# A change to a kernel

A Trainium2 kernel in Tile for eight cores. Each change is traced through the code before it is run; then its result is given, and at the end why.

## The reference

~~~python
import jax, jax.numpy as jnp
from jax import lax
import numpy as np
D_MODEL = 1024
BATCH = 1
SEQ = 1024
DEPTH = 1
N_META = 16
ROPE_THETA = 10000.0
EPS = 1e-6
BLOCK_Q = 128
MLA_HEADS = 8
MLA_Q_RANK = 256
MLA_KV_RANK = 128
MLA_NOPE_DIM = 64
MLA_ROPE_DIM = 32
MLA_QK_DIM = MLA_NOPE_DIM + MLA_ROPE_DIM
MLA_V_DIM = 64
DSA_HEADS = 8
DSA_HEAD_DIM = 64
IDX_HEADS = 8
IDX_DIM = 64
TOPK_MAX = 256
MIX_WIDTH = MLA_HEADS * MLA_V_DIM + DSA_HEADS * DSA_HEAD_DIM
IN_SIZES = (MLA_Q_RANK, MLA_KV_RANK, MLA_ROPE_DIM,
            DSA_HEADS * DSA_HEAD_DIM, DSA_HEADS * DSA_HEAD_DIM, DSA_HEADS * DSA_HEAD_DIM,
            IDX_HEADS * IDX_DIM, IDX_DIM, IDX_HEADS)
C_IN = sum(IN_SIZES)
D_FF_RAW = -(-8 * D_MODEL // 3)
D_FF = -(-D_FF_RAW // 256) * 256
kernel_name = 'hybrid_mla_dsa_meta_layer'
def rmsnorm(x, g):
    x32 = x.astype(jnp.float32)
    y = x32 * lax.rsqrt(jnp.mean(x32 * x32, axis=-1, keepdims=True) + EPS)
    return (y * g.astype(jnp.float32)).astype(x.dtype)
def rope(x, pos):
    half = x.shape[-1] // 2
    inv = jnp.power(ROPE_THETA, -jnp.arange(half, dtype=jnp.float32) / half)
    ang = pos.astype(jnp.float32)[:, None] * inv[None, :]
    cos = jnp.cos(ang)[:, None, :]
    sin = jnp.sin(ang)[:, None, :]
    x32 = x.astype(jnp.float32)
    x1, x2 = x32[..., :half], x32[..., half:]
    return jnp.concatenate([x1 * cos - x2 * sin, x2 * cos + x1 * sin], axis=-1).astype(x.dtype)
def to_blocks(a):
    b, tp = a.shape[0], a.shape[1]
    return a.reshape((b, tp // BLOCK_Q, BLOCK_Q) + a.shape[2:]).swapaxes(0, 1)
def from_blocks(a):
    a = a.swapaxes(0, 1)
    return a.reshape((a.shape[0], a.shape[1] * a.shape[2]) + a.shape[3:])
def causal_block_attention(q, k, v):
    tp = q.shape[1]
    scale = q.shape[-1] ** -0.5
    kpos = jnp.arange(tp)
    def one_block(args):
        qb, blk = args
        qpos = blk * BLOCK_Q + jnp.arange(BLOCK_Q)
        s = jnp.einsum('bqhd,bkhd->bhqk', qb, k, preferred_element_type=jnp.float32) * scale
        s = jnp.where((kpos[None, :] <= qpos[:, None])[None, None], s, -jnp.inf)
        p = jax.nn.softmax(s, axis=-1).astype(v.dtype)
        return jnp.einsum('bhqk,bkhd->bqhd', p, v)
    out = lax.map(one_block, (to_blocks(q), jnp.arange(tp // BLOCK_Q)))
    return from_blocks(out)
def indexed_sparse_attention(q, k, v, q_idx, k_idx, w_idx, topk):
    tp = q.shape[1]
    scale = q.shape[-1] ** -0.5
    idx_scale = IDX_DIM ** -0.5
    kpos = jnp.arange(tp)
    def one_block(args):
        qb, qib, wib, blk = args
        qpos = blk * BLOCK_Q + jnp.arange(BLOCK_Q)
        causal = kpos[None, :] <= qpos[:, None]
        logits = jnp.einsum('bqhd,bkd->bqhk', qib, k_idx, preferred_element_type=jnp.float32) * idx_scale
        score = jnp.einsum('bqh,bqhk->bqk', wib.astype(jnp.float32), jax.nn.relu(logits))
        score = jnp.where(causal[None], score, -jnp.inf)
        _, sel = lax.top_k(score, topk)
        valid = sel <= qpos[None, :, None]
        k_sel = jax.vmap(lambda kb, ib: kb[ib])(k, sel)
        v_sel = jax.vmap(lambda vb, ib: vb[ib])(v, sel)
        s = jnp.einsum('bqhd,bqkhd->bhqk', qb, k_sel, preferred_element_type=jnp.float32) * scale
        s = jnp.where(valid[:, None], s, -jnp.inf)
        p = jax.nn.softmax(s, axis=-1).astype(v.dtype)
        return jnp.einsum('bhqk,bqkhd->bqhd', p, v_sel)
    out = lax.map(one_block, (to_blocks(q), to_blocks(q_idx), to_blocks(w_idx), jnp.arange(tp // BLOCK_Q)))
    return from_blocks(out)
def hybrid_mixer(u, pos, topk, w_in, q_norm_g, w_uq, kv_norm_g, w_ukv, w_o):
    b, tp, _ = u.shape
    proj = u @ w_in
    splits = [int(v) for v in np.cumsum(IN_SIZES)[:-1]]
    c_q, c_kv, k_r, q_s, k_s, v_s, q_i, k_i, w_i = jnp.split(proj, splits, axis=-1)
    q = (rmsnorm(c_q, q_norm_g) @ w_uq).reshape(b, tp, MLA_HEADS, MLA_QK_DIM)
    q_mla = jnp.concatenate([q[..., :MLA_NOPE_DIM], rope(q[..., MLA_NOPE_DIM:], pos)], axis=-1)
    kv = (rmsnorm(c_kv, kv_norm_g) @ w_ukv).reshape(b, tp, MLA_HEADS, MLA_NOPE_DIM + MLA_V_DIM)
    k_rope = rope(k_r[:, :, None, :], pos)
    k_mla = jnp.concatenate([kv[..., :MLA_NOPE_DIM],
                             jnp.broadcast_to(k_rope, (b, tp, MLA_HEADS, MLA_ROPE_DIM))], axis=-1)
    v_mla = kv[..., MLA_NOPE_DIM:]
    o_mla = causal_block_attention(q_mla, k_mla, v_mla)
    q_s = rope(q_s.reshape(b, tp, DSA_HEADS, DSA_HEAD_DIM), pos)
    k_s = rope(k_s.reshape(b, tp, DSA_HEADS, DSA_HEAD_DIM), pos)
    v_s = v_s.reshape(b, tp, DSA_HEADS, DSA_HEAD_DIM)
    q_i = rope(q_i.reshape(b, tp, IDX_HEADS, IDX_DIM), pos)
    k_i = rope(k_i[:, :, None, :], pos)[:, :, 0, :]
    w_i = w_i * (IDX_HEADS ** -0.5)
    o_dsa = indexed_sparse_attention(q_s, k_s, v_s, q_i, k_i, w_i, topk)
    o = jnp.concatenate([o_mla.reshape(b, tp, MLA_HEADS * MLA_V_DIM),
                         o_dsa.reshape(b, tp, DSA_HEADS * DSA_HEAD_DIM)], axis=-1)
    return o @ w_o
def swiglu(u, w_gate, w_up, w_down):
    return (jax.nn.silu(u @ w_gate) * (u @ w_up)) @ w_down
def setup_float32(seed: int = 0) -> dict:
    key = jax.random.key(0)
    ks = jax.random.split(key, 16)
    f32 = jnp.float32
    def w(k, shape, fan_in):
        return jax.random.normal(k, shape, f32) * (fan_in ** -0.5)
    def g(k, shape):
        return 1.0 + 0.02 * jax.random.normal(k, shape, f32)
    return {
        'x': jax.random.normal(ks[0], (BATCH, SEQ, D_MODEL), f32),
        'meta_tokens': jax.random.normal(ks[1], (N_META, D_MODEL), f32),
        'attn_norm_g': g(ks[2], (DEPTH, D_MODEL)),
        'w_in': w(ks[3], (DEPTH, D_MODEL, C_IN), D_MODEL),
        'mla_q_norm_g': g(ks[4], (DEPTH, MLA_Q_RANK)),
        'w_uq': w(ks[5], (DEPTH, MLA_Q_RANK, MLA_HEADS * MLA_QK_DIM), MLA_Q_RANK),
        'mla_kv_norm_g': g(ks[6], (DEPTH, MLA_KV_RANK)),
        'w_ukv': w(ks[7], (DEPTH, MLA_KV_RANK, MLA_HEADS * (MLA_NOPE_DIM + MLA_V_DIM)), MLA_KV_RANK),
        'w_o': w(ks[8], (DEPTH, MIX_WIDTH, D_MODEL), MIX_WIDTH),
        'ffn_norm_g': g(ks[9], (DEPTH, D_MODEL)),
        'w_gate': w(ks[10], (DEPTH, D_MODEL, D_FF), D_MODEL),
        'w_up': w(ks[11], (DEPTH, D_MODEL, D_FF), D_MODEL),
        'w_down': w(ks[12], (DEPTH, D_FF, D_MODEL), D_FF),
        'final_norm_g': g(ks[13], (D_MODEL,)),
    }
def reference_float32(x, meta_tokens, attn_norm_g, w_in, mla_q_norm_g, w_uq, mla_kv_norm_g, w_ukv, w_o,
              ffn_norm_g, w_gate, w_up, w_down, final_norm_g):
    b, seq, _ = x.shape
    topk = min(TOPK_MAX, seq // 4)
    meta = jnp.broadcast_to(meta_tokens[None].astype(x.dtype), (b, N_META, D_MODEL))
    h = jnp.concatenate([meta, x], axis=1)
    t = h.shape[1]
    tp = -(-t // BLOCK_Q) * BLOCK_Q
    h = jnp.pad(h, ((0, 0), (0, tp - t), (0, 0)))
    pos = jnp.arange(tp, dtype=jnp.int32)
    for l in range(DEPTH):
        h = h + hybrid_mixer(rmsnorm(h, attn_norm_g[l]), pos, topk, w_in[l], mla_q_norm_g[l], w_uq[l],
                             mla_kv_norm_g[l], w_ukv[l], w_o[l])
        h = h + swiglu(rmsnorm(h, ffn_norm_g[l]), w_gate[l], w_up[l], w_down[l])
    h = rmsnorm(h, final_norm_g)
    return h[:, N_META:t]
_drawn_inputs = setup_float32
def setup_float32(seed=0):
    import zlib
    import numpy as np
    out = dict(_drawn_inputs(seed))
    spreads = {}
    factors = {'attn_norm_g': 5.028,
     'mla_q_norm_g': 8.0,
     'mla_kv_norm_g': 8.0,
     'ffn_norm_g': 3.887,
     'final_norm_g': 2.744}
    for name, (base, spread) in spreads.items():
        noise = np.random.default_rng([zlib.crc32(name.encode()), seed]).standard_normal(out[name].shape)
        drawn = base * np.exp(spread * noise) if base else spread * noise
        out[name] = __import__('jax').numpy.asarray(drawn.astype(out[name].dtype))
    for name, factor in factors.items():
        out[name] = (out[name] * factor).astype(out[name].dtype)
    return out
def setup_inputs():
    return {k: jnp.asarray(v).astype(jnp.bfloat16) for k, v in setup_float32(0).items()}
def reference(**inputs):
    out = reference_float32(**{k: v.astype(jnp.float32) for k, v in inputs.items()})
    return jax.tree.map(lambda v: v.astype(jnp.bfloat16), out)
~~~

## The kernel

This version passes the check below. Parts that the changes do not touch are left out, as marked.

~~~python
import ml_dtypes
import numpy as np
import concourse.bass as bass
from concourse import mybir
from concourse.libnrt import PhysicalAddress, get_dma_mask_from_physical, logical_to_physical_core_id
F32 = mybir.dt.float32
BF16 = mybir.dt.bfloat16
F16 = mybir.dt.float16
I32 = mybir.dt.int32
ALU = mybir.AluOpType
AF = mybir.ActivationFunctionType
AX = mybir.AxisListType
NEG = -1.0e30
EPS = 1e-6
NCORE = 8
NROUND = 11
def input_shard_spec():
    return {}
def _tables():
    def cs(pos, half):
        inv = np.power(np.float32(10000.0), -np.arange(half, dtype=np.float32) / np.float32(half)).astype(np.float32)
        ang = (pos.astype(np.float32)[:, None] * inv[None, :]).astype(np.float32).astype(np.float64)
        return np.cos(ang), np.sin(ang)
    def rows(pos):
        c, s = cs(pos, 32)
        c16, s16 = cs(pos, 16)
        return np.concatenate([c, c, -s, s, c16, c16, -s16, s16], axis=1)
# ... lines 28 to 37 left out
def kernel(tc, ins, outs):
    nc = tc.nc
    V, S, G, T, SY = nc.vector, nc.scalar, nc.gpsimd, nc.tensor, nc.sync
# ... lines 41 to 59 left out
    ):
        def f4(shape, dt=F32):
            return pf4.tile(shape, dt, name="f4", tag="f4")
        def f2(shape, dt=F32):
            return pf2.tile(shape, dt, name="f2", tag="f2")
        def b2(shape, dt=F16):
            return pb2.tile(shape, dt, name="b2", tag="b2")
        def W(shape):
            return pw.tile(shape, BF16, name="W", tag="W")
        def big(dt=F32, n=1024):
            return psb.tile([128, n], dt, name="big", tag="big")
        def sm(dt=F32, n=512):
            return pss.tile([128, n], dt, name="sm", tag="sm")
        def ac(dt=F32, n=512):
            return pss.tile([128, n], dt, name="ac", tag="ac")
        SYNC = mybir.DependencyInfo(mybir.DependencyClass.Sync, mybir.DependencyReason.DATA)
        def gate(dma, after):
            tc.add_manual_dep(dma.ins, after.ins.name, SYNC, reason="queue order")
        xb = cst.tile([128, 1024], BF16, name="xb")
        xmb = f2([16, 1024], BF16)
        tm = cst.tile([128, 256], F32, name="tm")
        tmm = cst.tile([128, 256], F32, name="tmm")
        eyeb = cst.tile([128, 128], BF16, name="eyeb")
        eyeh = cst.tile([128, 128], F16, name="eyeh")
        g8 = cst.tile([8, 128], BF16, name="g8")
        w_ki = wt.tile([128, 8, 72], BF16, name="w_ki")
        w_qi = W([128, 8, 512])
        gkv = cst.tile([128, 128], BF16, name="gkv")
        gq = cst.tile([128, 256], BF16, name="gq")
        w_kvr = wt.tile([128, 8, 160], BF16, name="w_kvr")
# ... lines 90 to 92 left out
        w_ukv = wt.tile([128, 1024], BF16, name="w_ukv")
        SY.dma_start(out=xb[:], in_=x.rearrange("o (i c) d -> (o c) i d", c=8)[bass.ds(pid, 1), :, :].rearrange("o i d -> (o i) d"))
        SY.dma_start(out=w_ki[:], in_=w_in[:, :, 2464:2536])
        S.dma_start(out=eyeb[:], in_=t_eyeb[:, :])
        S.dma_start(out=g8[:], in_=ins["attn_norm_g"][0].rearrange("(k p) -> k p", p=128))
        S.dma_start(out=xmb[:], in_=ins["meta_tokens"][:, :])
        warm = cst.tile([128, 1], F32, name="warm")
        mhalf = cst.tile([128, 1], F32, name="mhalf")
        V.memset(mhalf[:], -0.5)
        mone = cst.tile([128, 1], F32, name="mone")
        V.memset(mone[:], -1.0)
        two = cst.tile([128, 1], F32, name="two")
        V.memset(two[:], 2.0)
        S.activation(out=warm[:], in_=mhalf[:], func=AF.Square)
        SY.dma_start(out=tm[:], in_=t_main[bass.ds(pid, 1), :, :].rearrange("o i d -> (o i) d"))
        S.dma_start(out=eyeh[:], in_=t_eyeh[:, :])
        S.dma_start(out=tmm[:], in_=t_meta[:, :])
# ... lines 110 to 112 left out
        S.dma_start(out=gkv[:], in_=ins["mla_kv_norm_g"][0:1, :].to_broadcast([128, 128]))
        S.dma_start(out=gq[:], in_=ins["mla_q_norm_g"][0:1, :].to_broadcast([128, 256]))
        SY.dma_start(out=w_cq, in_=w_in[:, :, 0:256])
        w_ks, w_vs, w_qs = W([128, 8, 512]), W([128, 8, 512]), W([128, 8, 512])
        gf = cst.tile([128, 1024], BF16, name="gf")
        gfin = cst.tile([128, 1024], BF16, name="gfin")
        junk = wk.tile([128, 1040], BF16, name="junk")
        junk2 = wk.tile([128, 1040], BF16, name="junk2")
        def rstd(dst, ss, n, np_=128):
            V.tensor_scalar(out=dst, in0=ss, scalar1=1.0 / n, scalar2=EPS, op0=ALU.mult, op1=ALU.add)
            G.tensor_tensor(out=dst, in0=dst, in1=mhalf[0:np_, :], op=ALU.pow)
        st = cst.tile([128, 64], F32, name="st")
        stm = cst.tile([16, 16], F32, name="stm")
        uh = wk.tile([128, 8, 144], BF16, name="uh")
        ul = wk.tile([128, 8, 144], BF16, name="ul")
        uf = wk.tile([128, 8, 160], F16, name="uf")
        onesf = cst.tile([128, 128], F32, name="onesf")
        diag = cst.tile([128, 128], F32, name="diag")
        gT = cst.tile([128, 8], F32, name="gT")
        KIV = pw.tile([128, 2, 8, 256], F16, name="KIV", tag="W")
        KI, KV = KIV[:, 0], KIV[:, 1]
        KR = cst.tile([128, 8, 128], F16, name="KR")
        KS = pw.tile([128, 8, 512], F16, name="KS", tag="W")
        VS = W([128, 8, 512])
        w_o = [W([128, 4, 1024]) for _ in range(2)]
        kiM = cst.tile([128, 2, 16], F16, name="kiM")
        kvM = cst.tile([128, 256], F16, name="kvM")
        krM = cst.tile([128, 128], F16, name="krM")
        ksM = cst.tile([128, 4, 16], F16, name="ksM")
        vsM = cst.tile([128, 512], BF16, name="vsM")
        kiL = wk.tile([128, 256], F16, name="kiL")
        kvL = wk.tile([128, 256], F16, name="kvL")
        krL = wk.tile([128, 128], F16, name="krL")
        ksL = wk.tile([128, 512], F16, name="ksL")
        vsL = wk.tile([128, 512], BF16, name="vsL")
        qiT = wk.tile([128, 8, 128], F16, name="qiT", tag="qi2")
        cqT = wk.tile([128, 2, 128], F16, name="cqT")
        qT = wk.tile([128, 4, 8, 32], F16, name="qT")
        qaT = wk.tile([128, 4, 8, 32], F16, name="qaT")
        qsT = wk.tile([128, 4, 4, 2, 32], F16, name="qsT")
        wukT = wk.tile([64, 8, 128], BF16, name="wukT", tag="wk2")
        score = wk.tile([128, 1040], F32, name="score")
        mask = cst.tile([128, 1024], BF16, name="mask")
        mask4 = cst.tile([128, 1024], BF16, name="mask4")
        sel = cst.tile([128, 4, 4, 32], BF16, name="sel")
# ... lines 158 to 160 left out
        ET = mybir.EngineType
        ms = tc.manual_schedule(engines={ET.PE, ET.DVE, ET.Activation, ET.Pool})
        ms.__enter__()
        def send(slot, dst, src, pat="R p f -> S p R f", **kw):
            cc.remote_dma_broadcast_einops(dst, src, remote_sem=cc.sems[slot], repeat=pat, **kw)
            trig = cc.last_trigger
            cc.wait_inc(cc.sems[slot], 16, acquire=[dst])
            return trig
        SHUF = "R (b j) f -> S (R j) b f"
# ... lines 170 to 181 left out
        S.activation(out=junk[:, 0:1024], in_=xb[:], func=AF.Square, accum_out=st[:, 0:1])
# ... lines 183 to 190 left out
        def scaled_pe(r, n):
            V.tensor_scalar(out=diag[0:n, 0:n], in0=eyeh[0:n, 0:n], scalar1=r, scalar2=None, op0=ALU.mult)
            pr = ac()
            T.matmul(pr[:, 0:n], lhsT=onesf[0:n, :], rhs=diag[0:n, 0:n], start=True, stop=True)
            return pr
        def scaled(pr, src, n, lo):
            V.tensor_tensor(out=uf[:, :, lo:lo + n], in0=src, in1=pr[:, 0:n].unsqueeze(1).to_broadcast([128, 8, n]), op=ALU.mult)
        def proj(ps, w, lo, hi, both=False, meta=False, ks=range(8)):
            m = slice(128, 144) if meta else slice(0, 128)
            us = [uh, ul] if both else [uf]
            for k in ks:
                for j, u in enumerate(us):
                    T.matmul(ps, lhsT=u[:, k, m], rhs=w[:, k, lo:hi], start=(k == 0 and j == 0), stop=(k == 7 and j == len(us) - 1))
        def rope(out, src, nh, d, r, np_=128, tab=None, off=0, eng=None, add=None):
# ... lines 205 to 211 left out
            A = f2([128, 512])
            B = f2([128, 512])
            Av = A[0:np_, 0:nh * d].rearrange("p (n d) -> p n d", n=nh)
            Bv = B[0:np_, 0:nh * d].rearrange("p (n d) -> p n d", n=nh)
            def mul(o_, i_, t_):
                if r is None:
                    eng.tensor_tensor(out=o_, in0=i_, in1=t_, op=ALU.mult)
                else:
                    eng.scalar_tensor_tensor(out=o_, in0=i_, scalar=r, in1=t_, op0=ALU.mult, op1=ALU.mult)
# ... lines 221 to 225 left out
        def split_hl(r, np_, eng):
            d = wk2.tile([128, 4, 64], F16, name="kid")
            rb = r[0:np_, :].unsqueeze(1).to_broadcast([np_, 2, 64])
            eng.tensor_copy(d[0:np_, 0:2, :], rb)
            eng.tensor_tensor(out=d[0:np_, 2:4, :], in0=rb, in1=d[0:np_, 0:2, :], op=ALU.subtract)
            return d
        def ki_T(d, np_, dst):
            p2 = sm(F16, 1024)
            dv = d[0:np_].rearrange("p a b -> p (a b)")
            for j in range(2):
                T.transpose(p2[:, j * np_:(j + 1) * np_], dv[:, j * 128:(j + 1) * 128], eyeh[0:np_, 0:np_])
            S.copy(out=dst, in_=p2[:, 0:2 * np_])
        def kv_a(ps, np_, meta, tab, so=2):
            ss = (stm if meta else st)
            S.activation(out=junk[0:np_, 0:128], in_=ps[0:np_, 0:128], func=AF.Square, accum_out=ss[0:np_, so:so + 1])
            kr = wk2.tile([128, 32], F32, name="krs")
            S.copy(out=kr[0:np_, :], in_=ps[0:np_, 128:160])
            r = wk2.tile([128, 32], F16, name="krr")
            rstd(ss[0:np_, so + 1:so + 2], ss[0:np_, so:so + 1], 128, np_)
            rope(r[0:np_, :].unsqueeze(1), kr[0:np_, :].unsqueeze(1), 1, 32, None, np_, tab, 128, eng=G)
            return r
        def kv_b(ps, np_, meta, dr, so=2):
            ss = (stm if meta else st)
            V.scalar_tensor_tensor(out=dr[0:np_, :], in0=ps[0:np_, 0:128], scalar=ss[0:np_, so + 1:so + 2], in1=gkv[0:np_, :], op0=ALU.mult, op1=ALU.mult)
        def kv_T(r, np_, dt, dr):
            p2 = sm(F16, 1024)
            T.transpose(p2[:, 0:np_], dr[0:np_, :], eyeh[0:np_, 0:np_])
            T.transpose(p2[64:96, 128:128 + np_], r[0:np_, :], eyeh[0:np_, 0:np_])
            S.copy(out=dt[:, 0:np_], in_=p2[:, 0:np_])
            S.copy(out=dt[64:96, 128:128 + np_], in_=p2[64:96, 128:128 + np_])
        def qi_rows(pq):
            qr = f2([128, 4, 64])
            rope(qr[:], pq[:, 0:256].rearrange("p (n d) -> p n d", n=4), 4, 64, st[:, 1:2])
            qd = b2([128, 4, 128])
            S.copy(out=qd[:, :, 0:64], in_=qr[:])
            return qr, qd
        def qi_lo(qr, qd):
            V.tensor_tensor(out=qd[:, :, 64:128], in0=qr[:], in1=qd[:, :, 0:64], op=ALU.subtract)
        def qi_T(qd, hf):
            p2 = ac(F16, 1024)
            for h in range(4):
                T.transpose(p2[:, h * 128:(h + 1) * 128], qd[:, h, :], eyeh[:])
            S.copy(out=qiT[:, hf * 4:hf * 4 + 4, :].rearrange("p a b -> p (a b)"), in_=p2[:, 0:512])
# ... lines 269 to 276 left out
        S.activation(out=junkm[:], in_=xmb[:], func=AF.Square, accum_out=stm[:, 0:1])
        kir = wk2.tile([128, 64], F32, name="kir")
# ... lines 279 to 287 left out
        V.tensor_scalar(out=st[:, 8:16], in0=pki[:, 64:72], scalar1=(8 ** -0.5) * 0.125, scalar2=st[:, 1:2], op0=ALU.mult, op1=ALU.mult)
        rstd(stm[:, 1:2], stm[:, 0:1], 1024, 16)
        tmt = f2([128, 8, 16])
        V.tensor_tensor(out=tmt[:], in0=pmt[:, 0:128].rearrange("p (k c) -> p k c", k=8), in1=gT[:].unsqueeze(2).to_broadcast([128, 8, 16]), op=ALU.mult)
        V.tensor_copy(uh[:, :, 128:144], tmt[:])
        V.tensor_tensor(out=ul[:, :, 128:144], in0=tmt[:], in1=uh[:, :, 128:144], op=ALU.subtract)
        tb = cst.tile([128, 2 * NROUND + 2], F32, name="tb")
        tv = cst.tile([128, 8], F32, name="tv")
        cn = cst.tile([128, NROUND, 2], F32, name="cn")
        tw = cst.tile([128, NROUND, 2], F32, name="tw")
        tj = cst.tile([128, 2], F32, name="tj")
# ... lines 299 to 318 left out
        qi_lo(qr1, qd1)
        def KB(t, c0):
            return t[:, :, c0:c0 + 128].rearrange("p r (b j) -> p b r j", j=16)
        KIv = [KB(KI, 0), KB(KI, 128)]
        def idx_mm(h):
            pb = big()
            for half in range(2):
                for t in range(2):
                    T.matmul(pb[:, half * 512:(half + 1) * 512], lhsT=qiT[:, h, :], rhs=KIv[t][:, half * 4:half * 4 + 4], start=(t == 0), stop=(t == 1))
            return pb
        def idx_acc(h, pb):
            rl = f4([128, 1024])
            S.activation(out=rl[:], in_=pb[:], func=AF.Relu)
            if h == 0:
                V.tensor_scalar(out=score[:, 0:1024], in0=rl[:], scalar1=st[:, 8:9], scalar2=None, op0=ALU.mult)
            else:
                V.scalar_tensor_tensor(out=score[:, 0:1024], in0=rl[:], scalar=st[:, 8 + h:9 + h], in1=score[:, 0:1024], op0=ALU.mult, op1=ALU.add)
        X = {}
# ... lines 337 to 340 left out
        ffw = []
        def ff_load(n, after=None):
            for _ in range(n):
                b0, nb = groups_ff[len(ffw) // 3]
                which = len(ffw) % 3
                if which < 2:
                    t = W([128, 8, 512])
                    d = SY.dma_start(out=t[:, :, 0:nb * 128], in_=(wg_d, wu_d)[which][:, :, b0 * 128:(b0 + nb) * 128])
                else:
                    t = W([128, 4, 1024])
                    d = SY.dma_start(out=t[:, 0:nb, :], in_=wd_d[:, b0:b0 + nb, :])
                if after is not None:
                    gate(d, after)
                ffw.append(t)
        def c0():
            X["pc"] = ac()
            proj(X["pc"][:, 0:256], w_cq, 0, 256)
        def p0():
            S.activation(out=junk[:, 0:256], in_=X["pc"][:, 0:256], func=AF.Square, accum_out=st[:, 4:5])
            rstd(st[:, 5:6], st[:, 4:5], 256)
        def c1():
            X["pkv"] = sm()
            proj(X["pkv"][:, 0:160], w_kvr, 0, 160)
            qi_T(qd1, 1)
        def p1():
            X["krr"] = kv_a(X["pkv"], 128, False, tm)
            X["cqn"] = wk.tile([128, 256], F16, name="cqn")
            V.scalar_tensor_tensor(out=X["cqn"][:], in0=X["pc"][:, 0:256], scalar=st[:, 5:6], in1=gq[:], op0=ALU.mult, op1=ALU.mult)
        def c2():
            X["pki"] = ac()
            proj(X["pki"][0:16, 0:72], w_ki, 0, 72, both=True, meta=True)
            X["pkm"] = sm()
            proj(X["pkm"][0:16, 0:160], w_kvr, 0, 160, meta=True)
        def p2():
            kv_b(X["pkv"], 128, False, krL)
            X["kis"] = wk2.tile([128, 64], F32, name="kir")
            S.mul(out=X["kis"][0:16, :], in_=X["pki"][0:16, 0:64], mul=stm[:, 1:2])
            X["krm"] = kv_a(X["pkm"], 16, True, tmm)
            kr = wk2.tile([128, 64], F32, name="kirr")
            rope(kr[0:16, :].unsqueeze(1), X["kis"][0:16, :].unsqueeze(1), 1, 64, None, 16, tmm, eng=G)
            X["kdm"] = split_hl(kr, 16, G)
        def c3():
            X["pcq"] = sm(F16, 1024)
            for k in range(2):
                T.transpose(X["pcq"][:, k * 128:(k + 1) * 128], X["cqn"][:, k * 128:(k + 1) * 128], eyeh[:])
            X["puk"] = ac(BF16, 1024)
            for h in range(8):
                T.transpose(X["puk"][:, h * 128:(h + 1) * 128], w_ukv[:, h * 128:(h + 1) * 128], eyeb[:])
        def p3():
            S.copy(out=cqT[:].rearrange("p a b -> p (a b)"), in_=X["pcq"][:, 0:256])
            S.copy(out=wukT[:].rearrange("p a b -> p (a b)"), in_=X["puk"][0:64, :])
        def kv_pe(r, np_, dr):
            p2 = sm(F16, 1024)
            T.transpose(p2[:, 0:np_], dr[0:np_, :], eyeh[0:np_, 0:np_])
            T.transpose(p2[64:96, 128:128 + np_], r[0:np_, :], eyeh[0:np_, 0:np_])
            return p2
        def kv_ev(p2, np_, dt):
            S.copy(out=dt[:, 0:np_], in_=p2[:, 0:np_])
            S.copy(out=dt[64:96, 128:128 + np_], in_=p2[64:96, 128:128 + np_])
        def c4():
            X["pkt"] = kv_pe(X["krr"], 128, krL)
        def p4():
            kv_ev(X["pkt"], 128, kvL)
            send(1, KV, kvL[:])
            s_kr = send(2, KR[:], krL[:], SHUF, sizes={"b": 8})
            gate(SY.dma_start(out=w_qs[:], in_=w_in[:, :, 416:928]), s_kr)
            for i in range(2):
                gate(SY.dma_start(out=w_o[i][:], in_=ins["w_o"][0].rearrange("(k p) c -> p k c", p=128)[:, 4 * i:4 * i + 4, :]), s_kr)
            kv_b(X["pkm"], 16, True, krM)
        def c5():
            X["pu"] = []
            for mk, h0, h1 in ((sm, 0, 5), (ac, 5, 8)):
                ps = mk()
                X["pu"].append(ps)
                for k in range(2):
                    T.matmul(ps[:, 0:96 * (h1 - h0)], lhsT=cqT[:, k, :], rhs=w_uq[:, k, 96 * h0:96 * h1], start=(k == 0), stop=(k == 1))
        def p5():
            qms = [wk.tile([128, h1 - h0, 96], F16, name=f"qm{h0}") for h0, h1 in ((0, 5), (5, 8))]
            X["qm"] = [qms[0][:, h] for h in range(5)] + [qms[1][:, h] for h in range(3)]
            vs = [ps[:, 0:96 * n].rearrange("p (n d) -> p n d", n=n) for ps, n in zip(X["pu"], (5, 3))]
            for qm, v in zip(qms, vs):
                S.copy(out=qm[:, :, 0:64], in_=v[:, :, 0:64])
            for qm, v, n in zip(qms, vs, (5, 3)):
                rope(qm[:, :, 64:96], v[:, :, 64:96], n, 32, None, 128, tm, 128)
        def c6():
            ki_T(X["kdm"], 16, kiM[:].rearrange("p a b -> p (a b)"))
            kv_ev(kv_pe(X["krm"], 16, krM), 16, kvM)
# ... lines 428 to 435 left out
        def ks_a():
            X["pks"] = ac()
            proj(X["pks"][:], w_ks, 0, 512, ks=range(4))
        def ks_b():
            proj(X["pks"][:], w_ks, 0, 512, ks=range(4, 8))
            ksr = f2([128, 512])
            S.copy(out=ksr[:], in_=X["pks"][:])
            X["ksq"] = b2([128, 8, 64])
            rope(X["ksq"][:], ksr[:].rearrange("p (n d) -> p n d", n=8), 8, 64, None, eng=G)
# ... lines 445 to 451 left out
        S.mul(out=qT[0:96], in_=pq[0:96, :].rearrange("p (h g q) -> p g h q", h=8, g=4), mul=96 ** -0.5)
        rm = wk.tile([128, 8, 16], F32, name="rm")
        S.activation(out=rm[:].rearrange("p a b -> p (a b)"), in_=pm[:, 0:128], func=AF.Relu)
        V.tensor_tensor(out=rm[:], in0=rm[:], in1=st[:, 8:16].unsqueeze(2).to_broadcast([128, 8, 16]), op=ALU.mult)
        V.tensor_reduce(out=score[:, 1024:1040], in_=rm[:].rearrange("p a b -> p b a"), axis=AX.X, op=ALU.add)
# ... lines 457 to 464 left out
        for par in range(2):
            row = []
            for g in range(4):
                n = 256 * (g + 1)
                t = wk.tile([128, n + 128], BF16, name=f"P{par}{g}")
# ... lines 470 to 474 left out
        sm_t = cst.tile([128, 128], F32, name="smt")
        oT = wk.tile([128, 8, 128], BF16, name="oT", tag="qi2")
        oc = wk.tile([128, 8, 128], BF16, name="oc", tag="wk2")
        dmask = cst.tile([128, 1040], BF16, name="dmask")
        KVa, KVr = KB(KV, 0), KB(KV, 128)
        KSv = [KB(KS, 128 * a) for a in range(4)]
        def chunks(g):
            return [(0, 2 * g + 2)] if g < 2 else [(0, 4), (4, 2 * g + 2)]
        def mla_q(hg, g):
            return (t[:, g, 4 * hg:4 * hg + 4, :].rearrange("p h q -> p (h q)") for t in (qaT, qT))
        def mla_s(ps, hg, g):
            qa, qr_ = mla_q(hg, g)
            for b0, b1 in chunks(g):
                o = ps[:, 128 * b0:128 * b1]
                T.matmul(o, lhsT=qa, rhs=KVa[:, b0:b1], start=True, stop=False)
                T.matmul(o, lhsT=qr_, rhs=KVr[:, b0:b1], start=False, stop=True)
            c = slice(256 * g, 256 * g + 256)
            T.matmul(ps[:, c], lhsT=sel[:, g].rearrange("p h q -> p (h q)"), rhs=mask[:, c], start=False, stop=True, skip_group_check=True)
        def mla_m(o, hg, g):
            qa, qr_ = mla_q(hg, g)
            T.matmul(o, lhsT=qa, rhs=kvM[:, 0:16], start=True, stop=False)
            T.matmul(o, lhsT=qr_, rhs=kvM[:, 128:144], start=False, stop=True)
        def mla_pv(t):
            p, pT, nb = ac(), t["pT"], t["nb"]
            for i in range(nb):
                T.matmul(p[:, 0:128], lhsT=pT[:, i, :], rhs=KR[:, i, :] if i < nb - 1 else krM[:], start=(i == 0), stop=(i == nb - 1))
            t["pv"] = p
        def mla_od(t):
            t["od"] = wk2.tile([128, 128], BF16, name="od")
            S.mul(out=t["od"][:], in_=t["pv"][:, 0:128], mul=t["su"])
        def mla_oe(t):
            hg, g, p2 = t["hg"], t["g"], t["po"]
            S.copy(out=oc[:, 4 * hg:4 * hg + 4, 32 * g:32 * g + 32], in_=p2[:, 0:128].rearrange("p (h q) -> p h q", h=4))
        def dsa_s(ps, hg, g):
            for b0, b1 in chunks(g):
                for a in range(2):
                    o = ps[64 * a:64 * a + 64, 128 * b0:128 * b1]
                    T.matmul(o, lhsT=qsT[:, g, 2 * hg + a].rearrange("p b q -> p (b q)"), rhs=KSv[2 * hg + a][:, b0:b1], start=True, stop=False)
                    T.matmul(o, lhsT=sel[:, g, 0:2].rearrange("p h q -> p (h q)"), rhs=dmask[:, 128 * b0:128 * b1], start=False, stop=True)
        def dsa_m(o, hg, g):
            for a in range(2):
                T.matmul(o[64 * a:64 * a + 64], lhsT=qsT[:, g, 2 * hg + a].rearrange("p b q -> p (b q)"), rhs=ksM[:, 2 * hg + a, :], start=True, stop=False)
                T.matmul(o[64 * a:64 * a + 64], lhsT=sel[:, g, 0:2].rearrange("p h q -> p (h q)"), rhs=dmask[:, 1024:1040], start=False, stop=True)
        def dsa_pv(t):
            p, pT, nb, hg = ac(), t["pT"], t["nb"], t["hg"]
            for i in range(nb):
                for h in range(4):
                    hh = 4 * hg + h
                    rhs = VS[:, i, hh * 64:hh * 64 + 64] if i < nb - 1 else vsM[:, hh * 64:hh * 64 + 64]
                    T.matmul(p[32 * h:32 * h + 32, 0:64], lhsT=pT[:, i, 32 * h:32 * h + 32], rhs=rhs, start=(i == 0), stop=(i == nb - 1), tile_position=(0, 32 * h))
            t["pv"] = p
        def dsa_od(t):
            p = t["pv"]
            t["od"] = wk2.tile([128, 128], BF16, name="od")
            ov, iv = t["od"][:].rearrange("p (a b) -> p a b", a=2), p[:, 0:64].unsqueeze(1).to_broadcast([128, 2, 64])
            if t["last"]:
                V.tensor_scalar(out=ov, in0=iv, scalar1=t["su"], scalar2=None, op0=ALU.mult)
            else:
                S.mul(out=ov, in_=iv, mul=t["su"])
        def dsa_oe(t):
            hg, g, p2 = t["hg"], t["g"], t["po"]
            for b in range(2):
                iv = p2[64 * b:64 * b + 64, 0:128].rearrange("p (a b q) -> p a b q", a=2, b=2)[:, :, b, :]
                (V.tensor_copy if t["last"] else S.copy)(out=oT[64 * b:64 * b + 64, 4 + 2 * hg:6 + 2 * hg, 32 * g:32 * g + 32], in_=iv)
        tiles = []
# ... lines 540 to 546 left out
        def meta3_pe(kind):
            p9 = ac()
            m9 = X["m9"] = wk2.tile([128, 2, 16], F32, name="m9")
            for hg in range(2):
                (dsa_m if kind else mla_m)(p9[:, 16 * hg:16 * hg + 16], hg, 3)
            S.copy(out=m9[:].rearrange("p a b -> p (a b)"), in_=p9[:, 0:32])
        def meta3_v(kind):
            m9 = X["m9"]
            n2 = wk2.tile([128, 2], F32, name="n9")
            V.tensor_reduce(out=n2[:], in_=m9[:], axis=AX.X, op=ALU.max, negate=True)
            for hg in range(2):
                tiles[8 * kind + hg]["m9"] = m9[:, hg, :]
                tiles[8 * kind + hg]["n9"] = n2[:, hg:hg + 1]
        def s_S(t):
            t["ps"] = ac() if t["g"] == 0 else big()
            (dsa_s if t["kind"] else mla_s)(t["ps"], t["hg"], t["g"])
            if t["g"] < 3:
                (dsa_m if t["kind"] else mla_m)(t["ps"][:, t["n"]:t["n"] + 16], t["hg"], t["g"])
        def s_max(t):
            n = t["n"]
            if t["g"] < 3:
                V.tensor_reduce(out=t["nm"], in_=t["ps"][:, 0:n + 16], axis=AX.X, op=ALU.max, negate=True)
            else:
                V.tensor_reduce(out=t["nm"], in_=t["ps"][:], axis=AX.X, op=ALU.max, negate=True)
                V.tensor_tensor(out=t["nm"], in0=t["nm"], in1=t["n9"], op=ALU.min)
        def s_exp(t):
            n, P = t["n"], t["P"]
            if t["g"] < 3:
                S.activation(out=P[:, 0:n + 16], in_=t["ps"][:, 0:n + 16], func=AF.Exp, bias=t["nm"], accum_out=t["su"])
            else:
                S.activation(out=P[:, 0:n], in_=t["ps"][:], func=AF.Exp, bias=t["nm"], accum_out=t["su"])
                S.activation(out=P[:, n:n + 16], in_=t["m9"], func=AF.Exp, bias=t["nm"], accum_out=t["su2"])
        def s_sum(t, eng):
            if t["g"] == 3:
                eng.tensor_tensor(out=t["su"], in0=t["su"], in1=t["su2"], op=ALU.add)
            if eng is V:
                V.reciprocal(t["su"], t["su"])
            else:
                G.tensor_tensor(out=t["su"], in0=t["su"], in1=mone[:], op=ALU.pow)
        def s_T(t):
            nb = t["nb"]
            split = [nb] if nb <= 5 else [(nb + 1) // 2, nb // 2]
            t["pp"] = []
            i0 = 0
            for ns in split:
                pp = sm(BF16, 1024)
                for i in range(ns):
                    b = i0 + i
                    T.transpose(pp[:, i * 128:(i + 1) * 128], t["P"][:, b * 128:b * 128 + 128], eyeb[:])
                t["pp"].append((pp, i0, ns))
                i0 += ns
        def s_Te(t, k, eng):
            if k == 0:
                t["pT"] = wk2.tile([128, 9, 128], BF16, name="pT")
            if k < len(t["pp"]):
                pp, i0, ns = t["pp"][k]
                (S.copy if eng is S else V.tensor_copy)(out=t["pT"][:, i0:i0 + ns, :].rearrange("p a b -> p (a b)"), in_=pp[:, 0:ns * 128])
        def s_PV(t):
            (dsa_pv if t["kind"] else mla_pv)(t)
        def s_od(t):
            (dsa_od if t["kind"] else mla_od)(t)
        def s_O(t):
            t["po"] = sm(BF16, 1024)
            T.transpose(t["po"][:, 0:128], t["od"][:], eyeb[:])
        def s_oe(t):
            (dsa_oe if t["kind"] else mla_oe)(t)
        A, rA, top, thr = (st[:, c:c + 1] for c in (16, 18, 19, 28))
        s16 = wk.tile([128, 1040], F16, name="s16")
        v8 = cst.tile([128, 8], F32, name="v8")
        o8 = cst.tile([128, 8], F32, name="o8")
        def topk_begin():
            V.tensor_reduce(out=A, in_=score[:], axis=AX.X, op=ALU.max, apply_absolute_value=True)
            V.tensor_scalar(out=A, in0=A, scalar1=1.001, scalar2=1e-20, op0=ALU.mult, op1=ALU.add)
            V.reciprocal(rA, A)
            V.scalar_tensor_tensor(out=s16[:, 0:1024], in0=score[:, 0:1024], scalar=rA, in1=mask4[:], op0=ALU.mult, op1=ALU.add)
            V.tensor_scalar(out=s16[:, 1024:1040], in0=score[:, 1024:1040], scalar1=rA, scalar2=None, op0=ALU.mult)
            S.activation(out=score[:], in_=score[:], func=AF.Identity, scale=rA, bias=two[:])
        def rnd(n):
            V.tensor_scalar(out=junk[:], in0=s16[:], scalar1=tb[:, n:n + 1], scalar2=None, op0=ALU.is_ge, op1=ALU.add, accum_out=cn[:, n, 0:1])
            last_ = n == NROUND - 1
            V.tensor_scalar(out=tw[:, n, 1:2], in0=tb[:, n:n + 1], scalar1=2.0 if last_ else -(2.0 ** -(n + 1)), scalar2=None, op0=ALU.add)
            V.scalar_tensor_tensor(out=tj[:], in0=cn[:, n, :], scalar=255.5, in1=tw[:, n, :], op0=ALU.is_ge, op1=ALU.mult, accum_out=top if last_ else tb[:, n + 1:n + 2])
        def topk_finish_a():
            V.tensor_scalar(out=thr, in0=top, scalar1=-1.0, scalar2=None, op0=ALU.mult)
            X["cand"] = pf4.tile([128, 1040], F32, name="f4", tag="f4")
            V.scalar_tensor_tensor(out=X["cand"][:], in0=score[:], scalar=top, in1=score[:], op0=ALU.is_lt, op1=ALU.mult)
            S.activation(out=junk2[:], in_=score[:], func=AF.Sign, bias=thr, accum_out=tv[:, 4:5])
            G.tensor_scalar(out=tv[:, 5:6], in0=tv[:, 4:5], scalar1=-0.5, scalar2=256.0 - 520.0, op0=ALU.mult, op1=ALU.add)
            G.tensor_scalar(out=tv[:, 5:6], in0=tv[:, 5:6], scalar1=8.0, scalar2=1.0, op0=ALU.min, op1=ALU.max)
            G.tensor_scalar(out=o8[:], in0=tm[:, 240:248], scalar1=tv[:, 5:6], scalar2=None, op0=ALU.is_le)
            G.tensor_tensor(out=o8[:, 0:7], in0=o8[:, 0:7], in1=o8[:, 1:8], op=ALU.subtract)
        def topk_finish_b():
            V.max(out=v8[:], in_=X["cand"][:])
            V.scalar_tensor_tensor(out=o8[:], in0=v8[:], scalar=-1.0e29, in1=o8[:], op0=ALU.max, op1=ALU.mult, accum_out=tv[:, 6:7])
            V.tensor_scalar(out=dmask[:], in0=score[:], scalar1=tv[:, 6:7], scalar2=NEG, op0=ALU.is_lt, op1=ALU.mult)
        def meta_cols(w):
            ps = sm()
            for k in range(8):
                for q in range(4):
                    T.matmul(ps[32 * q:32 * q + 32, 0:128], lhsT=uf[:, k, 128:160], rhs=w[:, k, 128 * q:128 * q + 128], start=(k == 0), stop=(k == 7), tile_position=(0, 32 * q))
            return ps
        def qs_proj():
            pqs = ac()
            proj(pqs[:], w_qs, 0, 512)
            qsr = f2([128, 512])
            S.copy(out=qsr[:], in_=pqs[:])
            X["qsq"] = b2([128, 8, 64])
            rope(X["qsq"][:], qsr[:].rearrange("p (n d) -> p n d", n=8), 8, 64, None, eng=G)
        def vs_fin(ps):
            S.copy(out=vsL[:], in_=ps[:])
            s_vs = send(4, VS[:], vsL[:], SHUF, sizes={"b": 8})
            gate(SY.dma_start(out=gf[:], in_=ins["ffn_norm_g"][0:1, :].to_broadcast([128, 1024])), s_vs)
            gate(SY.dma_start(out=gfin[:], in_=ins["final_norm_g"].rearrange("(o d) -> o d", o=1).to_broadcast([128, 1024])), s_vs)
            ff_load(3, s_vs)
        def ks_T():
            pk = ac(F16, 1024)
            rv = X["ksq"][:].rearrange("p (a b) d -> p a (b d)", a=4)
            for a in range(4):
                T.transpose(pk[:, a * 128:(a + 1) * 128], rv[:, a, :], eyeh[:])
            S.copy(out=ksL[:], in_=pk[:, 0:512])
            send(3, KS[:], ksL[:])
        def ks_meta():
            pmk = meta_cols(w_ks)
            ksmr = f2([128, 128])
            X["ksmq"] = wk2.tile([128, 2, 64], F16, name="ksmq")
            S.copy(out=ksmr[:], in_=pmk[:, 0:128])
            rope(X["ksmq"][:], ksmr[:].rearrange("p (n d) -> p n d", n=2), 2, 64, None, 128, tmm, eng=G)
        def vs_meta():
            pmv = meta_cols(w_vs)
            for q in range(4):
                S.copy(out=vsM[0:16, 128 * q:128 * q + 128], in_=pmv[32 * q:32 * q + 16, 0:128])
        def qs_T():
            pqT = ac(F16, 1024)
            qv = X["qsq"][:].rearrange("p (a b) d -> p a (b d)", a=4)
            for a in range(4):
                T.transpose(pqT[:, a * 128:(a + 1) * 128], qv[:, a, :], eyeh[:])
            pv = pqT[:, 0:512].rearrange("p (a g q) -> p g a q", a=4, g=4)
            S.mul(out=qsT[0:64, :, :, 0, :], in_=pv[0:64], mul=0.125)
            S.mul(out=qsT[64:128, :, :, 1, :], in_=pv[64:128], mul=0.125)
            pkT = sm(F16, 1024)
            T.transpose(pkT[:, 0:128], X["ksmq"][:].rearrange("p a b -> p (a b)"), eyeh[:])
            S.copy(out=ksM[:], in_=pkT[:, 0:128].rearrange("p (a x) -> p a x", x=32)[:, :, 0:16])
        def mla_up():
            po = ac()
            for a in range(4):
                for b in range(2):
                    h = 2 * a + b
                    T.matmul(po[64 * b:64 * b + 64, a * 128:(a + 1) * 128], lhsT=w_ukv[:, h * 128 + 64:h * 128 + 128], rhs=oc[:, h, :], start=True, stop=True)
            S.copy(out=oT[:, 0:4, :].rearrange("p a b -> p (a b)"), in_=po[:])
        hg = b2([128, 1024], BF16)
        hgT = b2([128, 8, 128], BF16)
        acc = []
        def add_x(half):
            acc.append(big())
            T.matmul(acc[half][:, 0:512], lhsT=eyeb[:], rhs=xb[:, half * 512:half * 512 + 512], start=True, stop=False)
        def out_proj(half, ks):
            for k in ks:
                T.matmul(acc[half][:, 0:512], lhsT=oT[:, k, :], rhs=w_o[k // 4][:, k % 4, half * 512:half * 512 + 512], start=False, stop=(k == 7))
        def acc_sq(half, so):
            S.activation(out=junk[:, half * 512:half * 512 + 512], in_=acc[half][:, 0:512], func=AF.Square, accum_out=st[:, so + half:so + half + 1])
            if half == 0:
                V.tensor_scalar(out=st[:, so:so + 1], in0=st[:, so:so + 1], scalar1=1.0 / 1024, scalar2=EPS, op0=ALU.mult, op1=ALU.add)
            else:
                V.scalar_tensor_tensor(out=st[:, so:so + 1], in0=st[:, so + 1:so + 2], scalar=1.0 / 1024, in1=st[:, so:so + 1], op0=ALU.mult, op1=ALU.add)
                G.tensor_tensor(out=st[:, so:so + 1], in0=st[:, so:so + 1], in1=mhalf[:], op=ALU.pow)
        def half_proj(fin, w):
            ps = []
            def a():
                ps.append(ac())
                proj(ps[0][:], w, 0, 512, ks=range(4))
            def b():
                proj(ps[0][:], w, 0, 512, ks=range(4, 8))
                fin(ps[0])
            return a, b
        vs_a, vs_b = half_proj(vs_fin, w_vs)
        fill = {0: [ks_meta, vs_a], 1: [vs_b, vs_meta], 2: [qs_T], 11: [mla_up],
                12: [lambda: add_x(0), lambda: out_proj(0, [0])], 13: [lambda: out_proj(0, [1, 2, 3])],
                14: [lambda: add_x(1), lambda: out_proj(1, [0, 1])], 15: [lambda: out_proj(1, [2, 3])]}
        seq = [tiles[k] for k in (0, 1, 2, 3, 4, 5, 8, 6, 9, 7, 10, 11, 12, 13, 14, 15)]
        ahead = {5: [7, 8], 6: [], 7: [9, 10], 8: [], 9: [11]}
        rounds = {0: [4, 5, 6], 1: [7, 8, 9], 2: [10]}
        topk_begin()
        s_S(seq[0])
        meta3_pe(0)
        s_S(seq[1])
        rnd(0)
        meta3_v(0)
        s_max(seq[0])
        s_exp(seq[0])
        rnd(1)
# ... lines 737 to 741 left out
        for i, t in enumerate(seq):
            ns = rounds.get(i, [])
            s_T(t)
            for n in ns[0:1]:
                rnd(n)
            s_Te(t, 0, V if i >= 5 else S)
            s_Te(t, 1, V if t["kind"] else S)
            if i == 4:
                meta3_pe(1)
                meta3_v(1)
            s_sum(t, G if 2 <= i < 6 else V)
            for n in ns[1:2]:
                rnd(n)
            nxt = [seq[k] for k in ahead.get(i, [i + 2]) if k < 16]
            for u in nxt:
                s_S(u)
            if i + 1 < 16:
                s_exp(seq[i + 1])
            if i:
                s_O(seq[i - 1])
                s_oe(seq[i - 1])
            s_PV(t)
            s_od(t)
            if i == 3:
                topk_finish_b()
            for u in nxt:
                s_max(u)
            for n in ns[2:]:
                rnd(n)
            for f in fill.get(i, []):
                f()
            if i == 0:
                G.tensor_tensor(out=score[:, 0:1024], in0=score[:, 0:1024], in1=mask[:], op=ALU.add)
            if i == 2:
                topk_finish_a()
        out_proj(0, [4, 5])
        out_proj(1, [4, 5])
        s_O(tiles[15])
        s_oe(tiles[15])
        cc_cm.__exit__(None, None, None)
        def rows_T(half):
            p2 = sm(BF16, 1024)
            for k in range(4):
                T.transpose(p2[:, k * 128:(k + 1) * 128], hg[:, half * 512 + k * 128:half * 512 + (k + 1) * 128], eyeb[:])
            (V.tensor_copy if half else S.copy)(out=hgT[:, 4 * half:4 * half + 4, :].rearrange("p a b -> p (a b)"), in_=p2[:, 0:512])
        for half in range(2):
            out_proj(half, [6, 7])
            c = slice(half * 512, half * 512 + 512)
            V.tensor_tensor(out=hg[:, c], in0=acc[half][:, 0:512], in1=gf[:, c], op=ALU.mult)
        S.activation(out=warm[:], in_=tiles[15]["su"], func=AF.Silu)
        rows_T(0)
        rows_T(1)
        acc_sq(0, 20)
        acc_sq(1, 20)
        V.tensor_scalar(out=diag[:], in0=eyeh[:], scalar1=st[:, 20:21], scalar2=None, op0=ALU.mult)
        Rb = f2([128, 128])
        mT = cst.tile([128, 22, 128], BF16, name="mT")
        pgu = {}
        def ff_gu(i):
            b0, nb = groups_ff[i]
            if len(ffw) < 3 * i + 3:
                ff_load(3 * i + 3 - len(ffw))
            pgu[i] = (sm(), ac())
            for b in range(nb):
                for ps_, w in zip(pgu[i], ffw[3 * i:3 * i + 2]):
                    for k in range(8):
                        T.matmul(ps_[:, b * 128:(b + 1) * 128], lhsT=w[:, k, b * 128:(b + 1) * 128], rhs=hgT[:, k, :], start=(k == 0), stop=(k == 7))
        def ff_act(i):
            b0, nb = groups_ff[i]
            pg, pu = pgu.pop(i)
            n = nb * 128
            v = lambda t: t[:, 0:n].rearrange("p (b q) -> p b q", b=nb)
            rb = Rb[:].unsqueeze(1).to_broadcast([128, nb, 128])
            sg = f2([128, 512])
            su = f2([128, 512])
            V.tensor_tensor(out=v(sg), in0=v(pg), in1=rb, op=ALU.mult)
            V.tensor_tensor(out=v(su), in0=v(pu), in1=rb, op=ALU.mult)
            S.activation(out=sg[:, 0:n], in_=sg[:, 0:n], func=AF.Silu)
            V.tensor_tensor(out=mT[:, b0:b0 + nb, :].rearrange("p a b -> p (a b)"), in0=su[:, 0:n], in1=sg[:, 0:n], op=ALU.mult)
        def ff_down(i, halves=range(2)):
            b0, nb = groups_ff[i]
            for half in halves:
                c = slice(half * 512, half * 512 + 512)
                for b in range(nb):
                    T.matmul(acc[half][:, 0:512], lhsT=mT[:, b0 + b, :], rhs=ffw[3 * i + 2][:, b, c], start=False, stop=(b0 + b == 21), skip_group_check=True)
        ff_gu(0)
        pr = ac()
        T.matmul(pr[:, 0:128], lhsT=onesf[:], rhs=diag[:], start=True, stop=True)
        S.copy(out=Rb[:], in_=pr[:, 0:128])
        ff_act(0)
        for i in range(1, 6):
# ... lines 833 to 836 left out
        pieces = [(0, 256), (256, 640), (640, 1024)]
        every = [W([128, 7, c1 - c0]) for c0, c1 in pieces]
        for e in every:
            G.memset(e[:], 0.0)
        yo = b2([128, 1024], BF16)
        y = f2([128, 512])
        for half in range(2):
            ff_down(4, [half])
            ff_down(5, [half])
            acc_sq(half, 24)
            if half == 0:
                V.tensor_tensor(out=y[:], in0=acc[0][:, 0:512], in1=gfin[:, 0:512], op=ALU.mult)
        S.mul(out=yo[:, 0:512], in_=y[:], mul=st[:, 24:25])
        V.scalar_tensor_tensor(out=yo[:, 512:1024], in0=acc[1][:, 0:512], scalar=st[:, 24:25], in1=gfin[:, 512:1024], op0=ALU.mult, op1=ALU.mult)
        o_v = outs[0][0].rearrange("(i r) d -> i r d", r=8)
        SY.dma_start(out=o_v[:, 0, :], in_=yo[:])
        ms.__exit__(None, None, None)
        with tc.collective(replica_groups=groups, shared_outs=[e[:] for e in every], sems=3) as c2:
            for arm in tc.SwitchCoreId([ET.Pool], n=128):
# ... lines 856 to 859 left out
                if rank == 0:
                    c2.wait_entry_barrier(synchronizes=[])
                for i, (c0, c1) in enumerate(pieces):
                    if rank:
                        c2.remote_dma(every[i][:, rank - 1, :], yo[:, c0:c1], remote_sem=c2.sems[i], pid=to.pnc, routing_id=to.rid, dma_engine_mask=masks[rank])
                    else:
                        c2.wait_inc(c2.sems[i], sum(m.bit_count() for m in masks[1:]), acquire=[every[i][:]])
            for i, (c0, c1) in enumerate(pieces):
                SY.dma_start(out=o_v[:, 1:8, c0:c1], in_=every[i][:])
~~~

## The check

Each version is built for the chip and then run in the instruction-level simulator with its race detector on. The run must end, and the outputs must be finite and agree with the reference within bounds. A version can fail by a data race, a semaphore race, a deadlock, NaN or inf, wrong values, a read of memory that it has not written, or a refusal by the build. The simulator fills memory that was never written with NaN and refuses most reads of bytes that still belong to an earlier tile. Tile gives a tile its slot at its first write; tiles of one tag take their slots in the order in which the code first writes them, while other ready work may be reordered; a deadlock over slots is found when the kernel is built.

## Change 1, to the kernel above

~~~diff
--- before.py
+++ after.py
@@ -694,6 +694,7 @@
                     T.matmul(po[64 * b:64 * b + 64, a * 128:(a + 1) * 128], lhsT=w_ukv[:, h * 128 + 64:h * 128 + 128], rhs=oc[:, h, :], start=True, stop=True)
             S.copy(out=oT[:, 0:4, :].rearrange("p a b -> p (a b)"), in_=po[:])
         hg = b2([128, 1024], BF16)
+        hgq = [hg[:, 256 * q:256 * q + 256] for q in range(4)]
         hgT = b2([128, 8, 128], BF16)
         acc = []
         def add_x(half):
@@ -719,9 +720,10 @@
                 fin(ps[0])
             return a, b
         vs_a, vs_b = half_proj(vs_fin, w_vs)
-        fill = {0: [ks_meta, vs_a], 1: [vs_b, vs_meta], 2: [qs_T], 11: [mla_up],
-                12: [lambda: add_x(0), lambda: out_proj(0, [0])], 13: [lambda: out_proj(0, [1, 2, 3])],
-                14: [lambda: add_x(1), lambda: out_proj(1, [0, 1])], 15: [lambda: out_proj(1, [2, 3])]}
+        fill = {0: [ks_meta, vs_a], 1: [vs_b, vs_meta], 2: [qs_T], 10: [mla_up],
+                12: [lambda: add_x(0), lambda: out_proj(0, [0])], 13: [lambda: out_proj(0, [1, 2])],
+                14: [lambda: out_proj(1, [0, 1])], 15: [lambda: out_proj(0, [4, 5]), lambda: out_proj(1, [4, 5])]}
+        mid = {14: [lambda: out_proj(0, [3]), lambda: add_x(1)], 15: [lambda: out_proj(1, [2, 3])]}
         seq = [tiles[k] for k in (0, 1, 2, 3, 4, 5, 8, 6, 9, 7, 10, 11, 12, 13, 14, 15)]
         ahead = {5: [7, 8], 6: [], 7: [9, 10], 8: [], 9: [11]}
         rounds = {0: [4, 5, 6], 1: [7, 8, 9], 2: [10]}
@@ -752,6 +754,8 @@
             s_sum(t, G if 2 <= i < 6 else V)
             for n in ns[1:2]:
                 rnd(n)
+            for f in mid.get(i, []):
+                f()
             nxt = [seq[k] for k in ahead.get(i, [i + 2]) if k < 16]
             for u in nxt:
                 s_S(u)
@@ -774,23 +778,19 @@
                 G.tensor_tensor(out=score[:, 0:1024], in0=score[:, 0:1024], in1=mask[:], op=ALU.add)
             if i == 2:
                 topk_finish_a()
-        out_proj(0, [4, 5])
-        out_proj(1, [4, 5])
         s_O(tiles[15])
         s_oe(tiles[15])
         cc_cm.__exit__(None, None, None)
-        def rows_T(half):
-            p2 = sm(BF16, 1024)
-            for k in range(4):
-                T.transpose(p2[:, k * 128:(k + 1) * 128], hg[:, half * 512 + k * 128:half * 512 + (k + 1) * 128], eyeb[:])
-            (V.tensor_copy if half else S.copy)(out=hgT[:, 4 * half:4 * half + 4, :].rearrange("p a b -> p (a b)"), in_=p2[:, 0:512])
+        S.activation(out=warm[:], in_=tiles[15]["su"], func=AF.Silu)
         for half in range(2):
             out_proj(half, [6, 7])
-            c = slice(half * 512, half * 512 + 512)
-            V.tensor_tensor(out=hg[:, c], in0=acc[half][:, 0:512], in1=gf[:, c], op=ALU.mult)
-        S.activation(out=warm[:], in_=tiles[15]["su"], func=AF.Silu)
-        rows_T(0)
-        rows_T(1)
+        for qr in range(4):
+            half, c0 = qr // 2, qr % 2 * 256
+            V.tensor_tensor(out=hgq[qr], in0=acc[half][:, c0:c0 + 256], in1=gf[:, qr * 256:qr * 256 + 256], op=ALU.mult)
+            p2 = (sm if qr % 2 else ac)(BF16, 1024)
+            for k in range(2):
+                T.transpose(p2[:, k * 128:(k + 1) * 128], hgq[qr][:, k * 128:(k + 1) * 128], eyeb[:])
+            S.copy(out=hgT[:, 2 * qr:2 * qr + 2, :].rearrange("p a b -> p (a b)"), in_=p2[:, 0:256])
         acc_sq(0, 20)
         acc_sq(1, 20)
         V.tensor_scalar(out=diag[:], in0=eyeh[:], scalar1=st[:, 20:21], scalar2=None, op0=ALU.mult)
@@ -802,10 +802,11 @@
             if len(ffw) < 3 * i + 3:
                 ff_load(3 * i + 3 - len(ffw))
             pgu[i] = (sm(), ac())
-            for b in range(nb):
-                for ps_, w in zip(pgu[i], ffw[3 * i:3 * i + 2]):
-                    for k in range(8):
-                        T.matmul(ps_[:, b * 128:(b + 1) * 128], lhsT=w[:, k, b * 128:(b + 1) * 128], rhs=hgT[:, k, :], start=(k == 0), stop=(k == 7))
+            for ks in ([(0, 1), (2, 3), (4, 5), (6, 7)] if i == 0 else [range(8)]):
+                for b in range(nb):
+                    for ps_, w in zip(pgu[i], ffw[3 * i:3 * i + 2]):
+                        for k in ks:
+                            T.matmul(ps_[:, b * 128:(b + 1) * 128], lhsT=w[:, k, b * 128:(b + 1) * 128], rhs=hgT[:, k, :], start=(k == 0 and b == 0), stop=(k == 7), skip_group_check=True)
         def ff_act(i):
             b0, nb = groups_ff[i]
             pg, pu = pgu.pop(i)
~~~

### Trace

1. The diff, hunk by hunk.
 - `hgq`: four 256-column views of `hg` (tag b2). No new tile.
 - `fill`: `mla_up` moves from trip 11 to trip 10 (one `ac` tile, writes `oT[:, 0:4]`). The `out_proj` pieces are redistributed, and `[4, 5]` of both halves moves into trip 15.
 - `mid`: a new list run in trips 14 and 15, before the `s_S` lookahead. It holds `out_proj(0,[3])`, `add_x(1)` (a `big` tile) and `out_proj(1,[2,3])`.
 - Tail: `rows_T` is removed. The Silu warm-up moves ahead of the last `out_proj`. A four-trip loop over `qr` multiplies, transposes two blocks and copies, with PSUM from `ac`, `sm`, `ac`, `sm`.
 - `ff_gu`: for `i == 0` k runs outermost in pairs. `start` is now only `k == 0 and b == 0`, and `skip_group_check=True` is added.

2. `hgq` is formed before any write to `hg`. Slices are access patterns only. The first writer is `V.tensor_tensor(out=hgq[qr], ...)`, and the readers take `hgq[qr][:, k*128:(k+1)*128]`, so writes and reads both name bytes of the same tile. `hg` is still first written before `hgT`, so the b2 order is unchanged. Closed.

3. Does `mla_up` in trip 10 read an `oc` not yet written? It reads all eight heads of `oc`, which need MLA tiles 0 to 7. `seq` places tile 7 at index 9. Trip 10 runs `s_O(seq[9])` and `s_oe(seq[9])` under `if i:`, and the `fill` loop comes after them in the same trip. Every `oc` write therefore precedes the read in program order, and Tile makes the ACT-to-PE wait. `oT` already gets its first write in trip 7, from tile 8 at index 6, so its slot order does not move. Closed.

4. Can the extra `ac` in trip 10 jam the slots? The slot counts are left out, so two per tag are assumed. Trip 10 takes `pv` for seq[10], freed by `s_od`, then `po`, freed by the copy in `mla_up`. Trip 11 takes one `pv`. Trip 12 takes the scores of seq[14], tile 14, presumably g == 0 (the tile-building lines are left out), then a `pv`. Each allocation finds a slot whose last reader is earlier in the code. At trip 13 `s_S(seq[15])` takes the slot freed by `s_od` of trip 12, then `s_exp(seq[14])` frees the other before `s_PV`. No wait points to later work. Closed.

5. Sums over k, half 0: `add_x(0)` and [0] in trip 12, [1,2] in 13, [3] in mid 14, [4,5] in fill 15, [6,7] in the tail. Half 1: `add_x(1)` in mid 14, [0,1] in fill 14, [2,3] in mid 15, [4,5] in fill 15, [6,7] in the tail. Each k appears once per half, and the start comes first in each. `acc[1]` exists before any use, since `mid` 14 precedes `fill` 14. Closed.

6. Does `add_x(1)`, brought forward inside trip 14, find a `big` slot? Tiles 12 and 13 are the last score tiles in `big`, if tiles 14 and 15 have g == 0. `acc[0]` in trip 12 replaces the scores of seq[12], last read by `s_exp` in trip 11. `acc[1]` replaces those of seq[13], read by `s_exp` in trip 12. Trips 14 and 15 have no `s_S`, because `[i + 2]` gives 16 and 17. The old call was in the same trip, so only work inside trip 14 is crossed, and none of it allocates `big`. Closed.

7. Do `[4, 5]` in trip 15 read complete rows of `oT`? `dsa_oe` writes `oT[..., 4 + 2*hg:6 + 2*hg, ...]`. With hg alternating over tiles, hg 0 ends with tile 14, at index 14. Its `s_oe` is in trip 15, before `fill`. Only `s_oe(tiles[15])` comes later, for rows 6 and 7. The moved calls sit at the end of the last trip, with no instruction between there and the old place. Closed.

8. Warm-up: `tiles[15]["su"]` is written by `s_sum` in trip 15, and `s_od` has read it. `warm` has no reader among the printed lines. The copies and Squares after it are cheap functions, which the Trainium skill's page on ScalarE puts in every table set as filler. Closed.

9. The `qr` loop. qr=0: half 0, c0=0, `gf[:, 0:256]`, `ac`, `hgT[:, 0:2]`. qr=1: half 0, c0=256, `gf[:, 256:512]`, `sm`, `hgT[:, 2:4]`. qr=3: half 1, c0=256, `gf[:, 768:1024]`, `sm`, `hgT[:, 6:8]`. Block k of `hgT` is columns 128k to 128k+127 of `hg`, as in the removed `rows_T`. The multiply has one PSUM input and a bf16 SBUF output. Transpose input, identity and PSUM output are all bf16, and each output is 128 contiguous elements. The copy reads 0:256, exactly what two transposes wrote. Both `out_proj(half, [6, 7])` calls precede the reads of `acc`. Closed.

10. PSUM collisions: DVE reads `acc` while ACT later squares it, and PE writes the p2 banks. Tile serializes two engines on one bank of one tensor, and p2 lies in other tiles. `acc_sq(0, 20)` against the multiply on `acc[0]` is ordered that way. Slots: qr 0 and 2 take the two `ac`; `pgu[0]` takes the `ac` slot freed by the qr 0 copy, and `pr` the one freed by the qr 2 copy. All those copies wait only on earlier transposes. `sm` works alike with qr 1 and 3. No cycle.

11. `ff_gu`, the deepest change. Does clearing `start` for b > 0 leave stale sums? Take i=0 (nb at most 4, so the outputs fit one 2 KiB bank). Group (0,1), b=0: the first matmul into each of the two banks has k=0, b=0, so `start` is True for both. The Trainium skill's PSUM page states that such a matmul clears the written-bits of the whole 2 KiB bank over the quadrants it writes, here all four since the output has 128 partitions. k=1 then adds. b=1, k=0 comes with `start=False`: its columns have clear bits, so it overwrites and sets them; k=1 adds. Group (2,3) finds every column set and adds, and (6,7) ends with `stop` at k=7. No later `start` falls in the bank, so no partial sum is lost. Had the old `b`-wise `start` stayed, interleaving would have broken block 0; the new condition is what avoids that.

12. For i of 1 to 5, `ks` is `range(8)`: b=0 starts and finishes, then b=1, k=0 meets bits still clear from b=0's start and overwrites. The two tiles of the `zip` are separate banks, each with its own start. MATMULs complete in program order per the same page. The open-group check is skipped on every matmul, including those of b > 0 with no start of their own, and the simulator follows the bits. Closed.

13. `ff_gu(0)` for k in (0,1) needs only `hgT[:, 0:2]`, and its rows are all written before by the qr loop. The weights `ffw[0:3]` come from `ff_load(3, s_vs)`, unchanged. The removed `rows_T` owned no wait beyond Tile's own.

14. Weighing: no fault was found. The riskiest new access is the `start=False` write to block b=1 in `ff_gu`, closed by `start=(k == 0 and b == 0)` together with the bank-wide clear. The second is `mla_up` in trip 10, closed by `s_oe(seq[i - 1])`. The remaining doubt is the unseen slot counts and tile-building lines. The version is expected to pass.

Verdict before the run: it passes the check (chance of passing: 91 in 100).

### Result

The version passed the check.

## Why change 1 passed

A near version gave wrong values:

~~~text
AssertionError: relative error 2.065122e-01 > 2e-2
assert 0.20651215218610103 < 0.02
~~~

From that version to this one:

~~~diff
--- before.py
+++ after.py
@@ -782,4 +782,5 @@
         s_oe(tiles[15])
         cc_cm.__exit__(None, None, None)
+        S.activation(out=warm[:], in_=tiles[15]["su"], func=AF.Silu)
         for half in range(2):
             out_proj(half, [6, 7])
@@ -791,6 +792,4 @@
                 T.transpose(p2[:, k * 128:(k + 1) * 128], hgq[qr][:, k * 128:(k + 1) * 128], eyeb[:])
             S.copy(out=hgT[:, 2 * qr:2 * qr + 2, :].rearrange("p a b -> p (a b)"), in_=p2[:, 0:256])
-            if qr == 0:
-                S.activation(out=warm[:], in_=tiles[15]["su"], func=AF.Silu)
         acc_sq(0, 20)
         acc_sq(1, 20)
@@ -808,5 +807,5 @@
                     for ps_, w in zip(pgu[i], ffw[3 * i:3 * i + 2]):
                         for k in ks:
-                            T.matmul(ps_[:, b * 128:(b + 1) * 128], lhsT=w[:, k, b * 128:(b + 1) * 128], rhs=hgT[:, k, :], start=(k == 0), stop=(k == 7), skip_group_check=True)
+                            T.matmul(ps_[:, b * 128:(b + 1) * 128], lhsT=w[:, k, b * 128:(b + 1) * 128], rhs=hgT[:, k, :], start=(k == 0 and b == 0), stop=(k == 7), skip_group_check=True)
         def ff_act(i):
             b0, nb = groups_ff[i]
~~~

The riskiest place is the interleaved sum in `ff_gu`. For `i == 0` the loop runs k in pairs outermost, so all `nb` blocks of one PSUM bank are partial at once. The Trainium skill's PSUM page decides it: a matmul with the first flag clears the written-bits, not the data, of the whole 2 KiB bank over the quadrants it writes. Where a bit is clear, a later matmul overwrites.

In this version `start=(k == 0 and b == 0)` clears the bank once. Block 1's k=0 meets clear bits and overwrites; every later k meets set bits and adds.

The near version kept `start=(k == 0)`. There each block's k=0 clears the bits of the blocks before it, so when pair (2, 3) returns to block 0 its k=2 overwrites the sum of k=0 and 1. Every block of group 0 but the last loses two of eight terms, in gate and up alike. That fits its finite message, `relative error 2.065122e-01 > 2e-2`; the message names no instruction, but the only other difference between the two versions is the place of the Silu that writes `warm`, which no printed line reads. The original kernel had the same `start=(k == 0)` safely, because b was outermost: each block ran k=0 to 7 before the next start.

The `acc` sums survive the moves because each half's `add_x` still starts first and each k occurs once.

On a chip. No chip run of this version is shown, and a pass in the simulator leaves that open.

The trace in hindsight. Step 11 decided it, and it also foresaw the near version: "interleaving would have broken block 0". Recounted, every block except the last breaks, not block 0 alone.

Step 8 is false where it says of "copies and Squares" that the page "puts in every table set as filler": the ScalarE page names relu, copy, identity and abs there, and not Square. Nothing turned on it, since a compiler pass places the needed table loads.

Steps 4 and 10 guessed two slots per tag, and steps 4, 6 and 7 rested on left-out tile-building lines. The pass settles that no slot deadlock arises from the extra `ac` in trip 10 or the earlier `add_x(1)`.

To carry over. When a change interleaves several accumulation groups in one PSUM bank and the same quadrants, check that only the first matmul issued there carries `start`; each later `start` there makes the open groups overwrite their partial sums, and with `skip_group_check=True` no error is raised.
